# A change to a kernel

A Trainium2 kernel in raw Bass. Each change is traced through the code before it is run; then its result is given, and at the end why.

## The inputs

From the reference program:

~~~python
D_MODEL = 1024
BATCH = 1
SEQ = 1024
DEPTH = 2
N_MIXERS = 2
EPS = 1e-6
ATTN_HEADS = 16
ATTN_KV_HEADS = 4
ATTN_HEAD_DIM = D_MODEL // ATTN_HEADS
ATTN_GROUP = ATTN_HEADS // ATTN_KV_HEADS
WINDOW = 128
BLOCK = 128
ROPE_THETA = 500000.0
ROPE_DIM = ATTN_HEAD_DIM // 4
Q_W = ATTN_HEADS * ATTN_HEAD_DIM
KV_W = ATTN_KV_HEADS * ATTN_HEAD_DIM
MEM_LEN = 256
MEM_HEADS = 4
MEM_HEAD_DIM = 128
MEM_W = MEM_HEADS * MEM_HEAD_DIM
LRU_WIDTH = D_MODEL
LRU_BLOCKS = 8
LRU_BLOCK_DIM = LRU_WIDTH // LRU_BLOCKS
LRU_C = 8.0
CONV_WIDTH = 4
CONV_LEFT = (CONV_WIDTH - 1) // 2
ATTN_IN_W = Q_W + 2 * KV_W + MEM_W
LRU_IN_W = 2 * LRU_WIDTH + MEM_W
MIX_OUT_W = Q_W + MEM_W
D_FF = 4 * D_MODEL
NEG = -1e30
DEPTH_2 = 1
HEAD_DIM = 64
SB_HEADS = 8
SW_HEADS = 8
SW_KV_HEADS = 2
SB_WIDTH = SB_HEADS * HEAD_DIM
SW_WIDTH = SW_HEADS * HEAD_DIM
SW_KV_WIDTH = SW_KV_HEADS * HEAD_DIM
MIX_WIDTH = SB_WIDTH + SW_WIDTH
RMS_EPS = 1e-6
NEG_INF = -1e30
_drawn_inputs = setup_inputs
def setup_inputs(seed=0):
    out = dict(first_inputs(seed))
    for name, value in second_inputs(seed + 1).items():
        if name != "x":
            out[name + "_2"] = value
    return out
def setup_inputs(seed=0):
    import zlib
    import numpy as np
    out = dict(_drawn_inputs(seed))
    spreads = {}
    factors = {'mem_norm': 8.0,
     'attn_sinks': 8.0,
     'lru_ba': 8.0,
     'lru_bx': 8.0,
     'b_ada_2': 8.0,
     'norm_g_2': 8.0,
     'sinks_2': 64.0,
     'final_g_2': 27.767}
    for name, (base, spread) in spreads.items():
        noise = np.random.default_rng([zlib.crc32(name.encode()), seed]).standard_normal(out[name].shape)
        drawn = base * np.exp(spread * noise) if base else spread * noise
        out[name] = __import__('jax').numpy.asarray(drawn.astype(out[name].dtype))
    for name, factor in factors.items():
        out[name] = (out[name] * factor).astype(out[name].dtype)
    return out
~~~

## The kernel

This version passes the check below. Parts that the changes do not touch are left out, as marked.

~~~python
from contextlib import ExitStack
import numpy as np
import concourse.bass as bass
from concourse import mybir
F32 = mybir.dt.float32
F32R = mybir.dt.float32r
BF16 = mybir.dt.bfloat16
I32 = mybir.dt.int32
ALU = mybir.AluOpType
ACT = mybir.ActivationFunctionType
AX = mybir.AxisListType
KB = 1024
VEC = {}
def _vec_layout():
    at = 0
    for name, n in (("mix_norm0", 8), ("mix_norm1", 8), ("mlp_norm0", 8), ("mlp_norm1", 8), ("mem_norm", 8),
                    ("final_norm", 8), ("norm_g_2", 8), ("final_g_2", 8), ("conv_w", 32), ("conv_b", 8),
                    ("ba", 16), ("bx", 16), ("lam", 16), ("c", 8), ("b_ada", 24), ("sinks", 16), ("sinks2", 8)):
# ... lines 19 to 53 left out
    def barrier(self, engines=("pe", "act", "dve", "pool")):
# ... lines 55 to 87 left out
def program(nc, D, out, stop=None, dbg=None):
    ctx = ExitStack()
    with ctx:
        def sb(name, shape, dt=F32):
            return ctx.enter_context(nc.sbuf_tensor(name, shape, dt))
        Q = Queues(nc, ctx)
        def sem(name):
            return ctx.enter_context(nc.semaphore(name))
# ... lines 96 to 103 left out
        def A(o, i, f, *a, **kw):
            return act(lambda e: e.activation(o, i, f, **kw), *a)
        def TT(o, x, y, op, *a):
            return dve(lambda e: e.tensor_tensor(o, x, y, op), *a)
        def STT(o, x, s, y, op0, op1, *a):
            return dve(lambda e: e.scalar_tensor_tensor(out=o, in0=x, scalar=s, in1=y, op0=op0, op1=op1), *a)
# ... lines 110 to 113 left out
        NR, NS, LA = 4, 3, 2
        raw = sb("raw", [128, NR, 1024])
        wsp = sb("wsp", [128, NS, 2, 1024], F32R)
        H = sb("H", [128, 2, 8, 1024], F32R)
# ... lines 118 to 121 left out
        modT = sb("modT", [128, 24])
        sm = sb("sm", [128, 160])
        perm, ident, ones, invf = cf[:, 0:128], cf[:, 128:256], cf[:, 256:384], cf[:, 384:385]
        identb, maskL, maskR, maskD, zerob = (cb[:, i * 128:(i + 1) * 128] for i in range(5))
        PS = ctx.enter_context(nc.psum_tensor("PS", [128, 8, 512], F32))
        free = [[] for _ in range(8)]
        names = [0]
        def place(off, shape, dt=F32):
            names[0] += 1
            with ExitStack() as st:
                if off:
                    st.enter_context(nc.sbuf_tensor(f"pad{names[0]}", [128, int(off) // 4], F32))
                return st.enter_context(nc.sbuf_tensor(f"p{names[0]}", shape, dt))
        def V(name, i=0, n=1):
            return vec[:, VEC[name] + i:VEC[name] + i + n]
        def fz(ap):
            return ap.bitcast(F32)
        order = []
        def blocks(name, idx, pieces=8):
            for i in idx:
                order.append((name, i, pieces))
        blocks("kv0", range(8))
        blocks("kv1", range(8))
        blocks("in0", range(16))
        blocks("out0", range(12))
# ... lines 147 to 155 stand in the diff
            blocks("up1", range(4 * g, 4 * g + 4))
            blocks("dn1", range(4 * g, 4 * g + 4))
        blocks("in2", range(26))
        blocks("out2", range(8))
        s_raw = [sem(f"s_raw{i}") for i in range(NR)]
        loads, splits, uses = {}, {}, {}
        def load(b):
            if b >= len(order) or b in loads:
                return
            name, i, n = order[b]
            loads[b] = Q.dma(s_raw[b % NR], raw[:, b % NR, 0:n * 128], D[name][i, :, :],
                             splits.get(b - NR))
        def split(b):
            if b >= len(order) or b in splits:
                return
            load(b)
            n = order[b][2] * 128
            src = raw[:, b % NR, 0:n]
            h, l = wsp[:, b % NS, 0, 0:n], wsp[:, b % NS, 1, 0:n]
            o1 = A(h, src, ACT.Copy, loads[b], uses.get(b - NS), splits.get(b - NS))
            if order[b][0] in ("in1", "lruw"):
                o2 = pool(lambda e: e.tensor_tensor(l, src, fz(h), ALU.subtract), o1, uses.get(b - NS), loads[b],
                          splits.get(b - NS))
            else:
                o2 = TT(l, src, fz(h), ALU.subtract, o1, uses.get(b - NS), loads[b], splits.get(b - NS))
# ... lines 181 to 213 left out
        c_cb = A(cb[:, :], cb_raw[:, :], ACT.Copy, cbl)
        c_tri = A(triR[:, :, :].rearrange("p a b -> p (a b)"), tri_raw[:, :], ACT.Copy, tril)
        eps_ = 1e-6
        X = place(0, [128, 8, 1024])
        def mm(o, l, r, start, stop, *a, **kw):
            return pe(lambda e: e.matmul(o, l, r, start=start, stop=stop, **kw), *a)
        pair = [0]
        def take_pair():
            p = pair[0]
            pair[0] = (p + 1) % 4
            return p
        def project(name, count, K, rhs, evac, N=1024, first=None):
            later = first
            for n in range(count):
                p = take_pair()
                ps = PS[:, 2 * p:2 * p + 2, :].rearrange("p a b -> p (a b)")
                wait = [free[2 * p], free[2 * p + 1]]
                for k in range(K):
                    wh, wl, ready = piece(name)
                    rh, rl, ops = rhs(k)
                    for i, (w, r) in enumerate(((wh, rh), (wh, rl), (wl, rh))):
                        for c in range(0, N, 512):
                            m = min(512, N - c)
                            op = mm(ps[:, c:c + m], w, r[:, c:c + m], k == 0 and i == 0, k == K - 1 and i == 2,
                                    ready, ops, *wait)
                        wait = []
                    piece_done(op)
                if later:
                    later()
                fr, later = evac(n, p, ps[:, 0:N], op)
                free[2 * p] = free[2 * p + 1] = fr
            if later:
                later()
            return op
        def project_rows(name, C, T, lhs, evac):
            per = 512 // (128 * C)
            nb = T // per
            if nb % 2 == 0:
                ps_ = [take_pair() for _ in range(nb // 2)]
                banks = [b for p in ps_ for b in (2 * p, 2 * p + 1)]
            for x in banks:
                if per > 1:
                    mm(PS[:, x, :], zerob, cb[:, 0:512], True, False, c_cb, free[x], skip_group_check=True)
            for k in range(8):
# ... lines 258 to 266 left out
                for t in range(T):
                    x = banks[t // per]
                    dst = PS[:, x, (t % per) * n:(t % per) * n + n]
                    for i, (l, wi) in enumerate(((hh, 0), (hh, 1), (hl, 0))):
                        op = mm(dst, l[:, t * 128:t * 128 + 128], w[:, wi, :], per == 1 and k == 0 and i == 0,
                                k == 7 and i == 2, ready, ops, free[x] if k == 0 and per == 1 else None,
                                skip_group_check=per > 1)
                piece_done(op)
            view = [PS[:, banks[t // per], (t % per) * C * 128:(t % per + 1) * C * 128] for t in range(T)]
            fr = evac(view, op)
            for x in banks:
                free[x] = fr
        Hops = [None] * 8
        def Hk(k):
            return H[:, 0, k, :], H[:, 1, k, :], Hops[k]
        def prepare(k, src, g, *after):
            hh, hl = H[:, 0, k, :], H[:, 1, k, :]
            a = A(hh, src, ACT.Copy, *after, c_vec, scale=g)
            d = STT(hl, src, g, fz(hh), ALU.mult, ALU.subtract, a, *after)
# ... lines 286 to 288 left out
        class Stats:
            def __init__(self, acc, sqs, start=None):
                self.acc, self.sqs, self.used, self.op, self.start = acc, sqs, [start, start], None, start
            def add(self, k, src, *after, scale=1.0, every=False):
                if k == 0:
                    self.op = A(self.acc, src, ACT.Square, *after, self.start, scale=scale)
                    return
                sq = self.sqs[k % 2]
                a = A(sq, src, ACT.Square, *after, self.used[k % 2], scale=scale)
                if k < 7 or every:
                    self.op = self.used[k % 2] = TT(self.acc, self.acc, sq, ALU.add, a, self.op)
                else:
                    self.op = [self.op, a]
            def total(self, N=1024, one=False):
                p = take_pair()
                ps = PS[:, 2 * p:2 * p + 2, :].rearrange("p a b -> p (a b)")[:, 0:N]
                for c in range(0, N, 512):
                    m = min(512, N - c)
                    o = mm(ps[:, c:c + m], ones, self.acc[:, c:c + m], True, one, self.op, c_cf, free[2 * p],
                           free[2 * p + 1])
                    if not one:
                        o = mm(ps[:, c:c + m], ones, self.sqs[1][:, c:c + m], False, True)
                return p, ps, o
        def rsqrt(R, y, t, M, *after):
            N = M.shape[1]
            ends = []
            for c in range(0, N, 512):
                cs = slice(c, min(N, c + 512))
                ends.append(A(t[:, cs], M[:, cs], ACT.Ln, *after))
            for i, c in enumerate(range(0, N, 512)):
                cs = slice(c, min(N, c + 512))
                ends[i] = A(y[:, cs], t[:, cs], ACT.Exp, ends[i], scale=-0.5)
            for i, c in enumerate(range(0, N, 512)):
                cs = slice(c, min(N, c + 512))
                o = TT(t[:, cs], y[:, cs], y[:, cs], ALU.mult, ends[i])
                o = TT(t[:, cs], t[:, cs], M[:, cs], ALU.mult, o)
                o = TS(t[:, cs], t[:, cs], -0.5, 1.5, ALU.mult, ALU.add, o)
                ends[i] = TT(R[:, cs], y[:, cs], t[:, cs], ALU.mult, o)
            return ends
        def finish(st, R, M, y, t, N=1024):
            p, ps, o = st.total(N)
            m = TS(M, ps, 1.0 / 1024, eps_, ALU.mult, ALU.add, o)
            free[2 * p] = free[2 * p + 1] = [m]
            return rsqrt(R, y, t, M, m)
        bufs = {}
        def buf(off, N=1024):
            if (off, N) not in bufs:
                bufs[off, N] = place(off * KB, [128, N])
            return bufs[off, N][:, :]
        def to_parts(src, dst, count, *ready):
            for k in range(count):
                hh, hl = dst(k)[:2]
                a = A(hh, src(k), ACT.Copy, *ready)
                o = TT(hl, src(k), fz(hh), ALU.subtract, a, *ready)
            return [a, o]
        def attention_units(units, nkmax, off, scale, sink=None):
            Pb = place(off, [128, 2, 4, nkmax])
            PT = place(off + 8 * 4 * nkmax, [128, nkmax // 128, 512])
# ... lines 347 to 352 left out
            def scores(u, j):
                U = units[u]
                nk, hs = U["nk"], 2 * u + j
                if full:
                    b = 2 * (hs % 2)
                    S = PS[:, b:b + 2, 0:nk]
                    fr = free[b] + free[b + 1]
                else:
                    b = hs % 4
                    S = PS[:, b, :].rearrange("p (c k) -> p c k", c=2)[:, :, 0:nk]
                    fr = free[b]
# ... lines 364 to 369 left out
                if sink is not None:
                    sk = U["sink"][:, 2 * j:2 * j + 2]
                    o = STT(nb, mx, scale, sk, ALU.mult, ALU.max, o)
                    o = TS(nb, nb, -1.0, None, ALU.mult, None, o)
                    o2 = TT(es, sk, nb, ALU.add, o)
# ... lines 375 to 379 left out
                free[b] = [a]
                if full:
                    free[b + 1] = [a]
# ... lines 383 to 385 left out
            def normalise(x):
                u, j, nk, sm_, es, rc, a = x
                if sink is not None:
                    a = TT(sm_, sm_, es, ALU.add, a)
# ... lines 390 to 394 left out
            def turn(u, j):
                for kb in range(units[u]["nk"] // 128):
                    b = TB[kb]
                    for i in (2 * j, 2 * j + 1):
                        t_in = Pb[:, u % 2, i, kb * 128:(kb + 1) * 128]
                        t_out = PS[:, b, i * 128:(i + 1) * 128]
                        o = pe(lambda e, t_out=t_out, t_in=t_in: e.transpose(t_out, t_in, ident), probs[2 * u + j],
                               free[b])
# ... lines 403 to 405 left out
            def copies(u):
                pts[u] = []
                for kb in range(units[u]["nk"] // 128):
                    b, dst = TB[kb], PT[:, kb, :]
                    if kb % 2 == 0:
                        c = A(dst, PS[:, b, :], ACT.Copy, tdone[kb], pt_free[kb])
                    else:
                        c = dve(lambda e, dst=dst, b=b: e.tensor_copy(dst, PS[:, b, :]), tdone[kb], pt_free[kb])
                    free[b] = [c]
                    pts[u].append((dst, c))
            def values(u):
                U = units[u]
                ob = OB[(u // U.get("share", 1)) % len(OB)]
                o = U["pv"](pts[u], PS[:, ob, :], free[ob])
                for kb in range(U["nk"] // 128):
                    pt_free[kb] = o
                if "done" in U:
                    free[ob] = U["done"](PS[:, ob, :], o)
            n = len(units)
            pending = None
            for u in range(n + 2):
                for j in range(2):
                    x = scores(u, j) if u < n else None
                    if pending:
                        normalise(pending)
# ... lines 431 to 436 stand in the diff
                            copies(u - 1)
        MH = place(56 * KB, [128, 2, 8, 256], F32R)
        MHops = [None] * 8
        MHk = lambda k: (MH[:, 0, k, :], MH[:, 1, k, :], MHops[k])
        ln_exp()
        mst = Stats(buf(48, 256), [buf(49, 256), buf(50, 256)])
        for k in range(8):
            mst.add(k, MX[:, k, :], mloads[k // 2])
        MR = buf(51, 256)
        mr = finish(mst, MR, buf(52, 256), buf(53, 256), buf(54, 256), 256)
        mtmp = [buf(49, 256), buf(50, 256)]
        mused = [None, None]
        for k in range(8):
            o = STT(mtmp[k % 2], MX[:, k, :], V("mem_norm", k), MR, ALU.mult, ALU.mult, mr, mused[k % 2], c_vec)
            a = A(MH[:, 0, k, :], mtmp[k % 2], ACT.Copy, o)
            mused[k % 2] = TT(MH[:, 1, k, :], mtmp[k % 2], fz(MH[:, 0, k, :]), ALU.subtract, a)
            MHops[k] = [a, mused[k % 2]]
        mends = [a, mused[1], c_cb, c_tri]
        fillers = []
        def filler(n=1):
            for _ in range(min(n, len(fillers))):
                fillers.pop(0)()
# ... lines 459 to 469 left out
        def turns(shift):
            o = TS(kk, t2, 1.0 / TWO_PI, shift, ALU.mult, ALU.add, rope["t"])
            o = TS(kk, kk, MAGIC, None, ALU.add, None, o)
            rope["k"] = TS(kk, kk, MAGIC, None, ALU.subtract, None, o)
        def reduced(shift):
            o = STT(rr, kk, -C1, t2, ALU.mult, ALU.add, rope["k"], rope.get("sin"))
            o = STT(rr, kk, -C2, rr, ALU.mult, ALU.add, o)
            o = STT(rr, kk, -C3, rr, ALU.mult, ALU.add, o)
# ... lines 478 to 485 left out
        def softplus():
            lam = V("lam", 0, 16)
# ... lines 488 to 493 left out
            o = TT(z_, y_, t_, ALU.mult, o)
            o = TT(z2, z_, z_, ALU.mult, o)
            o = TS(s_, z2, 1.0 / 17, 1.0 / 15, ALU.mult, ALU.add, o)
            for d in (13, 11, 9, 7, 5, 3, 1):
                o = TT(s_, s_, z2, ALU.mult, o)
                o = TS(s_, s_, 1.0 / d, None, ALU.add, None, o)
            o = TT(s_, s_, z_, ALU.mult, o)
            o = TS(m_, lam, -1.0, 0.0, ALU.mult, ALU.max, o)
            o = STT(s_, s_, 2.0, m_, ALU.mult, ALU.add, o)
# ... lines 503 to 505 left out
            lamd["ready"] = TS(vec[:, hb:hb + 32], vec[:, hb:hb + 32], 0.5, None, ALU.mult, None, o)
        c4 = sm[:, 64:80]
        nc4 = sm[:, 80:96]
        fillers.append(softplus)
        x_box = {}
        def prepare0(k):
            if k == 0:
                x_box["st"] = Stats(buf(72), [buf(76), buf(92)], [rope["sin"], rope["r"]])
            prepare(k, X0[:, k, :], V("mix_norm0", k), xload[k])
            x_box["st"].add(k, X0[:, k, :], xload[k])
        fillers += [lambda k=k: prepare0(k) for k in range(8)]
        def mem_kv(l, MK, MV):
            ends = []
            def ev(n, p, ps, op):
                ends.append(A(MK[:, n, :], ps, ACT.Copy, op, *mends))
                filler(2)
                return [ends[-1]], None
            project(f"kv{l}", 4, 8, MHk, ev, N=256)
            def evv(views, op):
                for t, v in enumerate(views):
                    ends.append(A(MV[:, t, :], v, ACT.Copy, op, *mends))
                    filler()
# ... lines 528 to 534 stand in the diff
                for half in range(2):
                    def s(i, ps, fr, h=h, half=half):
                        t = half * 4 + i
                        return mm(ps, MQ[:, h, t * 128:(t + 1) * 128], MK[:, h, :], True, True, fr)
                    def pv(pts, ob, fr, h=h):
                        for kb, (pt, c) in enumerate(pts):
                            o = mm(ob, MV[:, kb, h * 128:(h + 1) * 128], pt, kb == 0, kb == 1, c, fr)
                        return o
                    def done(ob, o, h=h, half=half):
                        cs = slice(half * 512, half * 512 + 512)
                        hh, hl = MO[:, 0, h, cs], MO[:, 1, h, cs]
                        a = A(hh, ob, ACT.Copy, o, *mo_free)
# ... lines 547 to 552 stand in the diff
            for n in range(8):
                for kp in range(pairs):
                    kbs = [n + d for d in nbs if 0 <= n + d < 8]
                    for par in range(2):
                        rows = slice(64 * par, 64 * par + 64)
                        def s(i, ps, fr, n=n, kp=kp, kbs=kbs, par=par, rows=rows):
                            q = Qt[rows, kp * tiles + i, n * 128:(n + 1) * 128]
                            o = mm(ps, q, Kt[rows, kp, kbs[0] * 128:(kbs[-1] + 1) * 128], True, False, fr)
                            return bias(n, kbs, kp, par, i, ps)
                        def pv(pts, ob, fr, n=n, kp=kp, kbs=kbs, par=par):
                            for j, (pt, c) in enumerate(pts):
                                st = Vt[:, kbs[j], kp, 64 * par:64 * par + 128]
                                o = mm(ob, st, pt, par == 0 and j == 0, par == 1 and j == len(pts) - 1, c,
                                       fr if par == 0 else None)
                            return o
                        u = dict(nk=128 * len(kbs), s=s, pv=pv, sink=sinkv(kp, par), share=2)
                        if par == 1:
                            u["done"] = lambda ob, o, n=n, kp=kp: outf(n, kp, ob, o)
                        units.append(u)
            return units
        def out_proj(name, K, rhs, evac_op):
            st = Stats(buf(76), [buf(64), buf(68)])
# ... lines 575 to 578 left out
            return st, project(name, 8, K, rhs, ev)
# ... lines 580 to 582 left out
        def mlp(l, st, last_evac, extra=None):
# ... lines 584 to 593 left out
            for g in range(8):
                def up(n, p, ps, op):
                    d = TT(tb, ps, box["R"], ALU.mult, op, box["r"], used[0])
                    o = STT(qb, tb, 0.0, tb, ALU.max, ALU.mult, d, used[1])
                    used[0] = o
                    w = last.get("dn") or u_free
                    a2 = A(U[:, 0, n, :], qb, ACT.Copy, o, w)
                    used[1] = TT(U[:, 1, n, :], qb, fz(U[:, 0, n, :]), ALU.subtract, a2, w)
# ... lines 602 to 605 left out
                last["up"] = project(f"up{l}", 4, 8, Hk, up, first=hook if g == 0 else None)
# ... lines 607 to 610 left out
                def dn(n, p, ps, op, g=g):
                    last["dn"] = op
                    xl[n] = TT(X[:, n, :], X[:, n, :], ps, ALU.add, op, xl[n])
# ... lines 614 to 616 left out
                project(f"dn{l}", 8, 4, rhs, dn)
            return xl
        MK = place(0, [128, 4, 256])
        MV = place(4 * KB, [128, 2, 512])
        mem_kv(0, MK, MV)
# ... lines 622 to 632 left out
        MQ = place(64 * KB, [128, 4, 1024])
# ... lines 634 to 637 left out
        def columns(R, r):
            p = take_pair()
            for t in range(8):
                o = mm(PS[:, 2 * p, t:t + 1], R[0:1, t * 128:(t + 1) * 128], ones[0:1, 0:1], True, True, r,
                       free[2 * p])
            o = dve(lambda e: e.tensor_copy(Rc, PS[:, 2 * p, 0:8]), o)
            free[2 * p] = [o]
# ... lines 645 to 648 left out
        def qk(n, p, ps, op):
            dst = Qt[:, n, :] if n < 8 else Kt[:, n - 8, :]
            a = TT(dst, ps, R, ALU.mult, op, box["r"], rope_ready, *(x_read if n == 0 else []), *mk_sp)
            def later():
                p2 = take_pair()
                ps2 = PS[:, 2 * p2:2 * p2 + 2, :].rearrange("p a b -> p (a b)")
                for c in (0, 512):
                    o = mm(ps2[:, c:c + 512], perm, dst[:, c:c + 512], True, True, a, free[2 * p2], free[2 * p2 + 1])
                x = TT(t2, ps2, St, ALU.mult, o, t2_free[0])
                free[2 * p2] = free[2 * p2 + 1] = [x]
                y = TT(dst, dst, Ct, ALU.mult, a, o)
                t2_free[0] = TT(dst, dst, t2, ALU.add, y, x)
            return [a], later
        project("in0", 10, 8, Hk, qk, first=hook0)
        rc_op = columns(R, box["r"])
        def rows_to(Tv, by_rms, *after):
            def ev(views, op):
                ends = []
                for t, v in enumerate(views):
                    C = v.shape[1] // 128
                    src = v.rearrange("p (c a d) -> p c a d", c=C, a=2)
                    dst = Tv[:, t, :, :].rearrange("p c (a d) -> p c a d", a=3)[:, :, 0:3:2, :]
                    if by_rms:
                        ends.append(TS(dst, src, Rc[:, t:t + 1], None, ALU.mult, None, op, rc_op, *after))
                    elif (t * C // 4) % 2:
                        ends.append(A(dst, src, ACT.Copy, op, *after))
                    else:
                        ends.append(dve(lambda e, dst=dst, src=src: e.tensor_copy(dst, src), op, *after))
                return ends
            return ev
        project_rows("in0", 2, 8, Hk, rows_to(Vt, True, *kv_done))
        def by_R(T, R, r, *after):
            def ev(n, p, ps, op):
                return [TT(T[:, n, :], ps, R, ALU.mult, op, r, *after)], None
            return ev
        project("in0", 4, 8, Hk, by_R(MQ, R, box["r"], *kv_done))
        Q.barrier()
        def bias0(n, kbs, kp, par, i, ps):
            edges = [(kb, maskL if kb < n else maskR) for kb in kbs if kb != n]
            for j, (kb, m_) in enumerate(edges):
                c = kbs.index(kb) * 128
                o = mm(ps[:, c:c + 128], identb, m_, False, j == len(edges) - 1, c_cb)
            return o
        def out0(n, kp, ob, o):
            src = ob.rearrange("p (t q) -> p t q", t=4)
            cs = slice(n * 128, n * 128 + 128)
            hh, hl = H[:, 0, 4 * kp:4 * kp + 4, cs], H[:, 1, 4 * kp:4 * kp + 4, cs]
            a = A(hh, src, ACT.Copy, o)
            return [a, TT(hl, src, fz(hh), ALU.subtract, a, o)]
        def sinkv0(kp, par):
            c = 8 * kp + 4 * par
            return V("sinks", c, 4)
        attention_units(window_units(Qt, Kt, Vt, 2, 4, (-1, 0, 1), out0, bias0, sinkv0), 384, 80 * KB, 0.125, True)
        Q.barrier()
        MO = place(32 * KB, [128, 2, 4, 1024], F32R)
        mem_attention(MQ, MK, MV, MO, 80 * KB)
# ... lines 705 to 708 left out
        def MOk(k):
            return (H[:, 0, k, :], H[:, 1, k, :], None) if k < 8 else (MO[:, 0, k - 8, :], MO[:, 1, k - 8, :], None)
        st, o = out_proj("out0", 12, MOk, lambda n, ps, op: TT(X[:, n, :], X[:, n, :], ps, ALU.add, op, xl0[n]))
        for k in range(8):
            prepare(k, X[:, k, :], V("mlp_norm0", k), o)
        acc = place(80 * KB, [128, 3, 1024])
        ada_raw = place(92 * KB, [128, 1024])
        cond = sm[:, 96:104]
        ct = sm[:, 104:112]
        a = A(ct, V("c", 0, 8), ACT.Tanh, c_vec, scale=0.5)
        o = STT(cond, ct, 1.0, V("c", 0, 8), ALU.add, ALU.mult, a)
        cond_op = TS(cond, cond, 0.5, None, ALU.mult, None, o)
        s_ada = sem("s_ada")
        ada = dict(j=0, op=None, acc=[None] * 3)
        def ada_step():
            j = ada["j"]
            if j >= 24:
                return
            ada["j"] += 1
            k, t = divmod(j, 3)
            ld = Q.dma(s_ada, ada_raw[:, :], D["ada"][j, :, :], ada["op"], *(ends if j == 0 else []))
            if k == 0:
                o = TS(acc[:, t, :], ada_raw[:, :], cond[:, k:k + 1], None, ALU.mult, None, ld, cond_op)
            else:
                o = STT(acc[:, t, :], ada_raw[:, :], cond[:, k:k + 1], acc[:, t, :], ALU.mult, ALU.add, ld,
                        ada["acc"][t])
            ada["op"] = ada["acc"][t] = o
        sp1 = []
        st1 = []
# ... lines 738 to 753 stand in the diff
        MK = place(64 * KB, [128, 4, 256])
        MV = place(68 * KB, [128, 2, 512])
        R = buf(72)
        xcs = [buf(0), buf(92.5)]
        xs = place(4 * KB, [128, 2, 1024], F32R)
        G, gq = buf(12), buf(16)
        trs, tis, Tts, ats = (buf(20), buf(68)), (buf(24), buf(76)), (buf(28), buf(84.5)), (buf(64), buf(88.5))
        xbp = place(80 * KB, [128, 1027])
        L = dict(y=None)
        def hook1():
            L["R"], L["r"] = norm_of(st1[0])
            L["r"] = L["r"] + x_gone
        zp = [dve(lambda e: e.memset(xbp[:, 0:1], 0.0), mod_ready),
              dve(lambda e: e.memset(xbp[:, 1025:1027], 0.0), mod_ready)]
        y_free = Q.last("pe")
        def lru_x(n, p, ps, op):
            xc = xcs[n % 2]
            a = TT(xbp[:, 1:1025], ps, R, ALU.mult, op, L["r"], mod_ready, L.get("conv0"), L.get("conv"))
            b = A(xc, xbp[:, 0:1024], ACT.Identity, a, zp, L.get(("xc", n - 2)), scale=V("conv_w", n),
                  bias=V("conv_b", n))
            L["conv0"] = o = b
# ... lines 775 to 783 stand in the diff
            o = pool(lambda e: e.tensor_scalar(gq, gq, 0.044715, 1.0, ALU.mult, ALU.add), a)
            L["gq"] = pool(lambda e: e.tensor_tensor(gq, gq, G, ALU.mult), o, d)
            return [d], None
        def gates(n):
            gp = []
            for gi in range(4):
                p = take_pair()
                wh, wl, ready = piece("lruw")
                for i, (w, j) in enumerate(((wh, 0), (wh, 1), (wl, 0))):
                    for c in (0, 512):
                        op = mm(PS[:, 2 * p + c // 512, :], w, xs[:, j, c:c + 512], i == 0, i == 2, ready,
                                L["xs"], L["xsh"], free[2 * p], free[2 * p + 1])
                piece_done(op)
                d, i1 = gi // 2, (gi // 2) * 8 + n
                ps = PS[:, 2 * p:2 * p + 2, :].rearrange("p a b -> p (a b)")
                if gi % 2 == 0:
                    a = A(trs[d], ps, ACT.Tanh, op, L.get(("v", d)), L["r"], lam_ready, scale=0.5, bias=V("ba", i1))
                    L["tr"] = a
                else:
                    a = A(tis[d], ps, ACT.Tanh, op, L.get("h"), L["r"], scale=0.5, bias=V("bx", i1))
                    L[("o1", d)] = STT(tis[d], tis[d], 1.0, xcs[n % 2], ALU.add, ALU.mult, a, L["made"])
                    a3 = A(Tts[d], trs[d], ACT.Tanh, L["tr"], L.get(("u", d)), scale=c4[:, i1:i1 + 1],
                           bias=c4[:, i1:i1 + 1])
                    a4 = A(ats[d], trs[d], ACT.Exp, a3, L.get("h"), scale=nc4[:, i1:i1 + 1], bias=nc4[:, i1:i1 + 1])
                    a5 = A(trs[d], ats[d], ACT.Square, a4)
                    L[("a", d)] = a4
                    L[("v", d)] = STT(Tts[d], trs[d], 1.0, Tts[d], ALU.add, ALU.mult, a5)
                free[2 * p] = free[2 * p + 1] = [a]
            L["gates"] = op
            L[("xc", n)] = [L[("o1", 1)], L["xs"], L["xsh"]]
            a = A(gq, gq, ACT.Tanh, L["gq"], scale=0.7978845608028654)
            L["G"] = STT(G, gq, 1.0, G, ALU.add, ALU.mult, a)
            roots = [A(Tts[d], Tts[d], ACT.Sqrt, L[("v", d)], scale=0.25) for d in range(2)]
            for d in range(2):
                u = TT(tis[d], Tts[d], tis[d], ALU.mult, roots[d], L[("o1", d)])
                L[("u", d)] = u
                if d == 0:
                    dst, da, du = Y[:, n, :], ats[0], tis[0]
                else:
                    dst, da, du = tis[1][:, ::-1], ats[1][:, ::-1], tis[1][:, ::-1]
                L[("h", d)] = dve(lambda e, dst=dst, da=da, du=du: e.tensor_tensor_scan(
                    out=dst, data0=da, data1=du, initial=0.0, op0=ALU.mult, op1=ALU.add), u, L[("a", d)], y_free)
# ... lines 826 to 845 stand in the diff
        Hops[:] = [None] * 8
        st, o = out_proj("out1", 12, MOk, lambda n, ps, op: TT(X[:, n, :], X[:, n, :], ps, ALU.add, op, xl1[n]))
        for k in range(8):
            prepare(k, X[:, k, :], V("mlp_norm1", k), o)
        st2 = []
        def after1(n, o, up, u):
            if n == 0:
                st2.append(Stats(buf(76), [buf(64), buf(68)], u))
                st2.append(Stats(buf(80), [buf(84), buf(88)], u))
            st2[0].add(n, X[:, n, :], o, every=True)
            st2[1].add(n, X[:, n, :], o, scale=V("final_norm", n), every=True)
        mlp(1, st, after1)
        up1 = Q.last("pe")
        g2 = sm[:, 112:120]
        o = STT(g2, modT[:, 8:16], 1.0, V("norm_g_2", 0, 8), ALU.add, ALU.mult, mod_ready)
        g2_op = TT(g2, g2, V("final_norm", 0, 8), ALU.mult, o)
        R1, R2, M1, M, y, t = buf(72), buf(92), buf(88), buf(64), buf(68), buf(84)
        p, ps, o = st2[0].total(one=True)
        m = TS(M1, ps, 1.0 / 1024, eps_, ALU.mult, ALU.add, o, st2[1].op)
        free[2 * p] = free[2 * p + 1] = [m]
        p, ps, o = st2[1].total(one=True)
        m1 = TS(M1, M1, eps_, None, ALU.mult, None, m, o)
        m = STT(M, ps, 1.0 / 1024, M1, ALU.mult, ALU.add, o, m1)
        free[2 * p] = free[2 * p + 1] = [m]
# ... lines 870 to 872 left out
        for k in range(8):
            tmp = tm[k % 2]
            o = STT(tmp, X[:, k, :], g2[:, k:k + 1], R2, ALU.mult, ALU.mult, r12, g2_op, tused[k % 2])
            a = A(tmp, tmp, ACT.Identity, o, bias=modT[:, k:k + 1])
            a = A(H[:, 0, k, :], tmp, ACT.Copy, a, up1)
            tused[k % 2] = TT(H[:, 1, k, :], tmp, fz(H[:, 0, k, :]), ALU.subtract, a, up1)
# ... lines 879 to 882 left out
        for k in range(8):
            o = STT(X[:, k, :], X[:, k, :], V("final_norm", k), R1, ALU.mult, ALU.mult, r1, Hops[k])
            sp2.append(Q.dma(None, D["spill"][:, k, :], X[:, k, :], o, xl1[k]))
        SQ = place(32 * KB, [128, 4, 1024])
# ... lines 887 to 892 left out
        def copy_to(T, *after):
            def ev(n, p, ps, op):
                return [A(T[:, n, :], ps, ACT.Copy, op, *after)], None
            return ev
        project("in2", 4, 8, Hk, copy_to(SQ, up1))
        project("in2", 4, 8, Hk, copy_to(SK, up1))
        Q.add("act", None, *sv_free)
        project_rows("in2", 4, 8, Hk, rows_to(SV, False, *sv_free))
# ... lines 901 to 903 left out
        def gate_to(T):
            def ev(n, p, ps, op):
                t = gt[:, n % 2, :]
                a = A(t, ps, ACT.Tanh, op, gfree[n % 2], scale=0.5)
                o = STT(T[:, n, :], t, 1.0, ps, ALU.add, ALU.mult, a)
# ... lines 909 to 911 left out
        project("in2", 4, 8, Hk, gate_to(SG))
# ... lines 913 to 929 left out
        F = [dict() for _ in range(n_s)]
        got = lambda s, key: F[s].get(key) if s >= 0 else None
        def view(s):
            pr, hf, kb, par, top, grp = steps[s]
            c0 = max(0, kb - 4 * hf) * 128
            return (c0, PS[:, ZB[s % 4], c0:512], me[s % 3][:, c0:512], sps[:, s % 3, 0, c0:512],
                    sps[:, s % 3, 1, c0:512], tw[:, s % 3, c0:512], PS[:, AB[par], c0:512])
        def pe_scores(s):
# ... lines 938 to 940 left out
            if kb == top and par == 0:
                ob = OBK[grp % 2]
                mm(PS[:, ob, :], zerob, cb[:, 0:512], True, False, c_cb, free[ob], skip_group_check=True)
            o = mm(z, SK[rows, pr, kb * 128:(kb + 1) * 128], SQ[rows, pr, 512 * hf + c0:512 * hf + 512], True, False,
                   free[ZB[s % 4]], skip_group_check=True)
            if kb >= 4 * hf:
                o = mm(z[:, 0:128], identb, maskD, False, False, c_cb, skip_group_check=True)
            F[s]["qk"] = o
        def pe_cum(s):
            c0, z, m, sh, sl, t, ab = view(s)
            pr, hf, kb, par, top, grp = steps[s]
            if kb == top:
                F[s]["zero"] = mm(PS[:, AB[par], :], zerob, cb[:, 0:512], True, False, c_cb, free[AB[par]],
                                  skip_group_check=True)
            mm(z, triI, sh, False, False, F[s]["sh"], skip_group_check=True)
            F[s]["cum"] = mm(z, triI, sl, False, True, F[s]["sl"], skip_group_check=True)
        def pe_carry(s):
            c0, z, m, sh, sl, t, ab = view(s)
            if steps[s][2] > 0:
                mm(ab, onesN, sh, False, False, F[s]["add"], skip_group_check=True)
                F[s]["carry"] = mm(ab, onesN, sl, False, False, skip_group_check=True)
            else:
                free[AB[steps[s][3]]] = [F[s]["add"]]
                F[s]["carry"] = None
        def pe_values(s):
# ... lines 966 to 968 left out
            o = mm(PS[:, ob, c0:512], SV[:, kb, pr, 64 * par:64 * par + 128], t, False, False, F[s]["w"],
                   skip_group_check=True)
            F[s]["pv"] = o
            if kb == 0 and par == 1:
                cs = slice(512 * hf, 512 * hf + 512)
                free[ob] = [STT(SQ[:, pr, cs], PS[:, ob, :], 0.5, SG[:, pr, cs], ALU.mult, ALU.mult, o)]
        for s in range(n_s + 6):
# ... lines 976 to 981 left out
            if 0 <= v < n_s:
                c0, z, m, sh, sl, t, ab = view(v)
                o = STT(m, z, 0.125, m, ALU.mult, ALU.max, F[v]["ln"])
# ... lines 985 to 987 left out
            if 0 <= v < n_s:
                c0, z, m, sh, sl, t, ab = view(v)
                F[v]["sl"] = TT(sl, m, fz(sh), ALU.subtract, F[v]["sh"], got(v - 3, "carry"), got(v - 3, "cum"))
                pe_cum(v)
            v = s - 4
            if 0 <= v < n_s:
                c0, z, m, sh, sl, t, ab = view(v)
                F[v]["add"] = TT(t, t, ab, ALU.add, F[v]["zc"], got(v - 2, "carry"), F[v].get("zero"))
# ... lines 996 to 998 left out
                F[s]["min"] = TS(m, z, 0.125, 40.0, ALU.mult, ALU.min, F[s]["qk"], got(s - 3, "sl"), got(s - 3, "sh"))
            v = s - 1
            if 0 <= v < n_s:
                c0, z, m, sh, sl, t, ab = view(v)
                o = A(m, m, ACT.Exp, F[v]["min"])
                F[v]["ln"] = A(m, m, ACT.Ln, o, bias=1.0)
            v = s - 4
            if 0 <= v < n_s:
                c0, z, m, sh, sl, t, ab = view(v)
                F[v]["w"] = A(t, t, ACT.Exp, F[v]["add"], scale=0.125)
            v = s - 3
            if 0 <= v < n_s:
                c0, z, m, sh, sl, t, ab = view(v)
                F[v]["zc"] = A(t, z, ACT.Copy, F[v]["cum"], got(v - 3, "pv"))
                free[ZB[v % 4]] = [F[v]["zc"]]
        Q.barrier()
        WQ = place(48 * KB, [128, 4, 1024])
        WK = place(64 * KB, [128, 1, 1024])
        WV = place(68 * KB, [128, 8, 1, 192])
        WG = place(0, [128, 4, 1024])
        wb = place(74 * KB, [128, 8, 256], BF16)
        gt = place(88 * KB, [128, 2, 1024])
# ... lines 1021 to 1033 stand in the diff
            return mm(ps, identb, wb[:, hd, c:256], False, True, wbl)
# ... lines 1035 to 1045 stand in the diff
        Hops[:] = [None] * 8
        st, o = out_proj("out2", 8, Hk, lambda n, ps, op: STT(X[:, n, :], ps, modT[:, 16 + n:17 + n], X[:, n, :],
                                                              ALU.mult, ALU.add, op, xl3[n]))
        R, r = norm_of(st)
        s_out = sem("s_out")
        for k in range(8):
            o = STT(X[:, k, :], X[:, k, :], V("final_g_2", k), R, ALU.mult, ALU.mult, r)
            od = Q.dma(s_out, out[:, k, :], X[:, k, :], o)
        Q.add("sp", None, od, *sp1, *sp2, *mk_sp)
        assert at[0] == len(order), (at, len(order))
        block = ctx.enter_context(nc.Block())
        Q.emit(block)
def _pieces(W):
    K, N = W.shape
    P = W.reshape(K // 128, 128, N // 128, 128).transpose(2, 0, 1, 3).reshape(-1, 128, 128)
    return _pack(P)
def _pack(P, n=8):
    return np.ascontiguousarray(P.reshape(-1, n, 128, 128).transpose(0, 2, 1, 3).reshape(-1, 128, n * 128))
def _rows(W):
    K, N = W.shape
    return _pack(W.reshape(K // 128, 128, N // 128, 128).transpose(0, 2, 1, 3).reshape(-1, 128, 128))
def _down(W):
# ... lines 1068 to 1071 left out
def _constants():
# ... lines 1073 to 1081 left out
    cf = np.concatenate([perm, np.eye(128, dtype=np.float32), np.ones((128, 128), np.float32), invf], axis=1)
# ... lines 1083 to 1092 left out
def kernel(**inputs):
    import concourse.bacc as _bacc
    from concourse.bass_utils import run_bass_kernel_spmd as _run
    I = {k: np.asarray(v) for k, v in inputs.items()}
# ... lines 1097 to 1119 left out
    ada = I["w_ada_2"][0].reshape(8, 128, 3, 1024).transpose(0, 2, 1, 3).reshape(24, 128, 1024)
# ... lines 1121 to 1132 left out
    arrays = {
# ... lines 1134 to 1137 left out
        "out2": out2, "ada": ada,
# ... lines 1139 to 1153 left out
~~~

## The check

Each version is built for the chip and then run in the instruction-level simulator with its race detector on. The run must end, and the outputs must be finite and agree with the reference within bounds. A version can fail by a data race, a semaphore race, a deadlock, NaN or inf, wrong values, a read of memory that it has not written, or a refusal by the build. The simulator fills memory that was never written with NaN and refuses most reads of bytes that still belong to an earlier tile.

## Change 1, to the kernel above

~~~diff
--- before.py
+++ after.py
@@ -147,9 +147,10 @@
         for g in range(8):
             blocks("up0", range(4 * g, 4 * g + 4))
             blocks("dn0", range(4 * g, 4 * g + 4))
+        blocks("in1", [0, 1, 2])
         for n in range(8):
-            blocks("in1", [2 * n, 2 * n + 1])
             blocks("lruw", [n], 4)
+            blocks("in1", [x for x in (2 * n + 3, 2 * n + 4) if x < 16])
         blocks("in1", range(16, 20))
         blocks("out1", range(12))
         for g in range(8):
@@ -431,6 +432,8 @@
                     pending = x
                     if j == 1 and u >= 2:
                         values(u - 2)
+                    if j == 0 and u < n and "side" in units[u]:
+                        units[u]["side"]()
                     if 1 <= u <= n:
                         turn(u - 1, j)
                         if j == 1:
@@ -528,7 +531,8 @@
                 return ends[-2:]
             project_rows(f"kv{l}", 4, 2, MHk, evv)
             return ends
-        def mem_attention(MQ, MK, MV, MO, off, *mo_free):
+        def mem_attention(MQ, MK, MV, MO, off, side=None):
+            mo_free = []
             units = []
             tail = []
             for h in range(4):
@@ -547,6 +551,8 @@
                         d = TT(hl, ob, fz(hh), ALU.subtract, a, o, *mo_free)
                         return [a, d]
                     units.append(dict(nk=256, s=s, pv=pv, done=done))
+                    if side:
+                        units[-1]["side"] = lambda k=h + 4 * half: mo_free.extend(side(k))
             attention_units(units, 256, off, 128 ** -0.5)
         def window_units(Qt, Kt, Vt, pairs, tiles, nbs, outf, bias, sinkv):
             units = []
@@ -738,16 +744,18 @@
         def after0(n, o, up, u):
             if n == 0:
                 st1.append(Stats(buf(76), [buf(64), buf(68)], u))
+            if n == 1:
+                pp = take_pair()
+                for j in range(24):
+                    q = mm(PS[:, 2 * pp, j:j + 1], acc[:, j // 8, (j % 8) * 128:(j % 8) * 128 + 128], ones[:, 0:1], True, True,
+                           free[2 * pp], ada["acc"])
+                ada["mod"] = TT(modT[:, :], PS[:, 2 * pp, 0:24], V("b_ada", 0, 24), ALU.add, q)
+                free[2 * pp] = [ada["mod"]]
             sp1.append(Q.dma(None, D["spill"][:, n, :], X[:, n, :], o))
             prepare(n, X[:, n, :], V("mix_norm1", n), o, up)
             st1[0].add(n, X[:, n, :], o)
         mlp(0, st, after0, ada_step)
-        pp = take_pair()
-        for j in range(24):
-            o = mm(PS[:, 2 * pp, j:j + 1], acc[:, j // 8, (j % 8) * 128:(j % 8) * 128 + 128], ones[:, 0:1], True, True,
-                   free[2 * pp], ada["acc"])
-        mod_ready = TT(modT[:, :], PS[:, 2 * pp, 0:24], V("b_ada", 0, 24), ALU.add, o)
-        free[2 * pp] = [mod_ready]
+        mod_ready = ada["mod"]
         x_gone = sp1 + [h for k in range(8) for h in Hops[k]] + [st1[0].op[0], st1[0].op[1]]
         Y = place(32 * KB, [128, 8, 1024])
         MQ = place(0, [128, 4, 1024])
@@ -775,9 +783,11 @@
             for tap in (1, 2, 3):
                 o = STT(xc, xbp[:, tap:tap + 1024], V("conv_w", tap * 8 + n), xc, ALU.mult, ALU.add, o)
             L["conv"] = L["made"] = o
+            return [a], None
+        def lru_parts(n):
+            xc, o = xcs[n % 2], L["made"]
             L["xsh"] = A(xs[:, 0, :], xc, ACT.Copy, o, L.get("gates"))
             L["xs"] = TT(xs[:, 1, :], xc, fz(xs[:, 0, :]), ALU.subtract, L["xsh"], L.get("gates"))
-            return [a], None
         def lru_g(n, p, ps, op):
             d = TT(G, ps, R, ALU.mult, op, L["r"], L.get("y"))
             a = A(gq, G, ACT.Square, d, L.get("G"))
@@ -826,20 +836,22 @@
             o = pool(lambda e: e.tensor_tensor(Y[:, n, :], Y[:, n, :], tis[1], ALU.add), L[("h", 0)], L[("h", 1)])
             L["h"] = [L[("h", 0)], o]
             L["late"] = lambda: L.update(y=STT(Y[:, n, :], Y[:, n, :], 0.5, G, ALU.mult, ALU.mult, o, L["G"]))
+        project("in1", 1, 8, Hk, lambda _, p, ps, op: lru_x(0, p, ps, op), first=hook1)
+        lru_parts(0)
         for n in range(8):
-            project("in1", 1, 8, Hk, lambda _, p, ps, op, n=n: lru_x(n, p, ps, op), first=hook1 if n == 0 else None)
-            if n:
-                L["late"]()
             project("in1", 1, 8, Hk, lambda _, p, ps, op, n=n: lru_g(n, p, ps, op))
+            if n < 7:
+                project("in1", 1, 8, Hk, lambda _, p, ps, op, n=n: lru_x(n + 1, p, ps, op))
             gates(n)
-        L["late"]()
+            if n < 7:
+                lru_parts(n + 1)
+            L["late"]()
         project("in1", 4, 8, Hk, by_R(MQ, R, L["r"], L["y"], L["G"], L["gates"], L[("xc", 7)], L[("xc", 6)]))
         L["mk"] = [Q.dma(None, MK[:, :, :], D["mk"], *mk_sp, L["y"]), Q.dma(None, MV[:, :, :], D["mv"], L["y"])]
         Q.barrier()
-        h_ready = to_parts(lambda k: Y[:, k, :], Hk, 8)
         MO = place(32 * KB, [128, 2, 4, 1024], F32R)
         Q.add("pe", None, *L["mk"])
-        mem_attention(MQ, MK, MV, MO, 80 * KB, *h_ready)
+        mem_attention(MQ, MK, MV, MO, 80 * KB, lambda k: to_parts(lambda _: Y[:, k, :], lambda _: Hk(k), 1))
         ends = Q.barrier()
         ln_exp()
         xl1 = [Q.dma(None, X[:, k, :], D["spill"][:, k, :], sp1[k], *ends) for k in range(8)]
@@ -1021,13 +1033,14 @@
         gfree[:] = [None, None]
         wb_raw = place(80 * KB, [128, 8, 256])
         wbl = Q.dma(None, wb_raw[:, :, :], D["swb"], *Q.barrier())
-        wbl = A(wb[:, :, :], wb_raw[:, :, :], ACT.Copy, wbl)
         pool(lambda e: e.memset(WV[:, :, :, 64:128], 0.0))
         project("in2", 4, 8, Hk, copy_to(WQ))
+        wbl = A(wb[:, :, :], wb_raw[:, :, :], ACT.Copy, wbl)
         project("in2", 1, 8, Hk, copy_to(WK))
         project_rows("in2", 1, 8, Hk, rows_to(WV, False))
         project("in2", 4, 8, Hk, gate_to(WG))
         Q.barrier()
+        to_parts(lambda k: SQ[:, k, :], Hk, 4)
         def bias2(n, kbs, kp, par, i, ps):
             hd = 4 * par + i
             c = 0 if len(kbs) == 2 else 128
@@ -1035,11 +1048,13 @@
         def out2(n, kp, ob, o):
             cs = slice(n * 128, n * 128 + 128)
             src = ob.rearrange("p (t q) -> p t q", t=4)
-            return [STT(WQ[:, :, cs], src, 0.5, WG[:, :, cs], ALU.mult, ALU.mult, o)]
+            o = STT(WQ[:, :, cs], src, 0.5, WG[:, :, cs], ALU.mult, ALU.mult, o)
+            a = A(H[:, 0, 4:8, cs], WQ[:, :, cs], ACT.Copy, o)
+            TT(H[:, 1, 4:8, cs], WQ[:, :, cs], fz(H[:, 0, 4:8, cs]), ALU.subtract, a)
+            return [o]
         attention_units(window_units(WQ, WK, WV, 1, 4, (-1, 0), out2, bias2, lambda kp, par: V("sinks2", 4 * par, 4)),
                         256, 80 * KB, 0.125, True)
         Q.barrier()
-        to_parts(lambda k: SQ[:, k, :] if k < 4 else WQ[:, k - 4, :], Hk, 8)
         ends = Q.barrier()
         ln_exp()
         xl3 = [Q.dma(None, X[:, k, :], D["spill"][:, k, :], sp2[k], *ends) for k in range(8)]
~~~

### Trace

1. The diff, hunk by hunk.
 - Block order: `in1` 0, 1, 2 come first, then for each n `lruw` n followed by `in1` 2n+3 and 2n+4. This touches the `raw` and `wsp` slots by order index.
 - `attention_units`: a `side` callback runs at j == 0.
 - `mem_attention`: `mo_free` becomes a local list that grows. It guards `MO` at 32..64 KB.
 - `after0`: the 24 modulation matmuls move into output block n == 1, with one PSUM pair, `acc` at 80..92 KB, and `modT`.
 - `lru_x` is split, and `lru_parts` writes `xs`.
 - The LRU loop runs x(n+1) ahead of gates(n).
 - `Y` is converted to `H` inside the memory attention.
 - The `wb` conversion runs after the `WQ` projection.
 - `SQ` goes to `H` 0..3 before the last attention. `out2` writes `H` 4..7. The old conversion goes away.

2. Weight order. Consumption is x(0) = in1 0; g(0) = 1, x(1) = 2, lruw 0; g(1) = 3, x(2) = 4, lruw 1. The list reads 0, 1, 2, lruw0, 3, 4, lruw1. In the middle, n = 3 consumes 7, 8, lruw3, and the list after lruw2 gives 7, 8, then lruw3. At the end, n = 6 consumes 13, 14, lruw6 and n = 7 consumes 15, lruw7. The list gives lruw5, 13, 14, lruw6, 15 (16 is filtered by `x < 16`), lruw7. Then come 16..19. The orders agree, even blocks still feed x and odd blocks g, and the total is unchanged, so `assert at[0] == len(order)` keeps its count.

3. Modulation in `after0`. `project` holds pair p while evac runs, so does `take_pair()` hit it? It returns (p+1)%4, a different pair, and the matmuls wait `free[2 * pp]`. Then `free[2 * pp] = [ada["mod"]]` guards bank 2pp, and bank 2pp+1 keeps its older list. A later `project` waits on both. The result is named `q`, so the parameter `o` still reaches the spill and `prepare`. Each matmul writes its own column with start and stop. The Trainium skill says `first_mm` clears bits and not data, so the 24 columns survive.

4. Is `acc` complete at that moment? `ada_step` returns after 24 calls. Its call site inside `mlp` is in left-out lines, so the count before group 7 cannot be read off. The guard `if j >= 24: return` indicates more than 24 calls. One call per up block gives 32 (24 reached in group 5), and one per down block gives 64. Nothing printed shows a shortfall. The waits are on operations already emitted, so PE cannot wait on something behind it.

5. `mod_ready` is now earlier. Who leaned on it as an end-of-MLP marker? The `zp` memsets write `xbp` at 80 KB, 4108 bytes, which overlays `acc` alone among the printed tiles, and `mod_ready` follows the PE reads of `acc`. `xc` at 92.5 KB overlays `ada_raw`, whose last reader precedes `ada["acc"]`. `buf(0)` overlays `X`, guarded by `L["r"]` with `x_gone` (spills, Hops, stats), which DVE waits in `a` and ACT receives through `a`. `Y` overlays the 32..64 KB region, and the scan waits `y_free = Q.last("pe")`, now the last dn matmul. The Trainium skill states that matmuls complete in program order, so every earlier PE read in that region is finished too. `Tts[1]` and `ats[1]` in 84.5..92.5 KB follow gate matmuls, which are later on PE than the `acc` reads. All closed.

6. x(n+1) before gates(n): does `xc` get overwritten? x(1) writes `xcs[1]` while gates(0) reads `xcs[0]`. x(2) writes `xcs[0]` and waits `L.get(("xc", 0))`, set by gates(0) as o1(1), xs(0), xsh(0). In the middle, x(5) waits ("xc", 3), set in gates(3), which is before x(5) is emitted in iteration 4. x(7) waits ("xc", 5). In gates(n), `L["made"]` names the convolution of n+1. That is a DVE operation already ahead of the STT, and `xc` n was finished earlier: xsh(n) waited for it and the gate matmuls waited for xsh(n).

7. `xs` has one buffer. lru_parts(n+1) is called after gates(n), so its `L.get("gates")` is the last gate matmul of n. lru_parts(0) takes the None. Its region 4..12 KB overlays `X`, but xsh waits `made`, which descends from `L["r"]`. In gates(n), `L["xs"]` and `L["xsh"]` are still those of n, since lru_parts(n+1) has not run. `xbp` reuse waits `conv0` and `conv` as before.

8. `late` now runs at the end of the same iteration. lru_g(n+1) waits `L["y"]` before overwriting `G`, and its Square waits `L["G"]`. `late` takes `L["G"]` of n, since gates(n+1) has not run. The final MQ projection at 0..16 KB waits y, G, gates, xc 7 and xc 6, covering `xcs[0]`, `xs` and `G`. All edges point to earlier emitted operations, so no cycle appears.

9. `Y` against `MO`. `Y[k]` lies at 32+4k KB. `MO[0, h]` lies on `Y[h]` and `MO[1, h]` on `Y[h+4]`. Unit u = 2h+half calls `side` with k = h+4*half. For h = 0, `Y[0]` is converted at u = 0 and `Y[4]` at u = 1, while values(0) is called at u = 2, j = 1. For h = 2, k = 2 and 6 go at u = 4, 5, and values(4) at u = 6. For h = 3, the calls are at u = 6, 7 and values(6) at u = 8. `*mo_free` is expanded when `done` runs, so both the ACT and the DVE reader of each overlaid block are in the wait. Later `Y` blocks are not touched by earlier h. The barrier before it covers the writers of `Y` and the PE readers of `H`. The `k=` default binds correctly, and `Hk(k)` supplies both halves.

10. Layer-0 call: `mem_attention(MQ, MK, MV, MO, 80 * KB)` gets side None and an empty list, and its units have no `side` key. Window units have none either.

11. `wb`: 74..78 KB, beside `WV` ending at 74 KB. `wb_raw` at 80..88 KB is apart from `gt` at 88 KB, so nothing overwrites it before the ACT copy. A barrier stands between that copy and the attention tiles at 80 KB. `bias2` captures the reassigned `wbl`.

12. `SQ` to `H` 0..3 comes after the barrier that ends the in2 projections, the last PE readers of `H`. In `out2` the ACT copy waits the STT and the subtraction waits the copy. Shapes are [128, 4, 128] on all sides, and row 4+t receives `WQ[:, t]`, as the old `WQ[:, k - 4]` did. Only `o` reads the PSUM bank, so returning `[o]` frees it correctly. Two columns sets of different n are disjoint, so later scores do not read the changed `WQ`. The barriers that follow cover both `H` writers before out2, and `X` is reloaded only after `ends`. Two barriers in a row add only repeated waits as far as the printed code shows.

13. Weighing. No fault was found. The riskiest new access is the write of `MO` over `Y`, closed by `mo_free.extend(side(k))` running two units ahead of `done`. Next is the early read of `acc`, which rests on the left-out call site of `ada_step`. The forecast is that the version passes.

Verdict before the run: it passes the check (chance of passing: 88 in 100).

### Result

The version passed the check.

## Why change 1 passed

A near version failed with a data race:

~~~text
RaceCondition: Single-core race (core 0)
READ(p6) without proper synchronization with prior op WRITE(p6) which is DVE instruction #1121, but this READ is only synchronized with DVE instructions through #1119. The current op is SDMA packets on HWDGE queue of SP (qSPDynamicHW) engines 0,1,2,3,4,5,6,7,8,9,10,11,12,13,14,15 (#163 on engine 0).
Prior Instruction I-6731 : DVE TensorTensor wait:S[s_pe]>=376 out=[dt.float32@p6_set+1024:[[8192, 128], [1, 1024]]] in=[dt.float32@p6_set+1024:[[8192, 128], [1, 1024]], dt.float32@PS_set+1024:[[4096, 128], [1, 1024]]] op=AluOpType.add  update:S[s_dve]++1
[cut]
~~~

From that version to this one:

~~~diff
--- before.py
+++ after.py
@@ -748,7 +748,7 @@
                 pp = take_pair()
                 for j in range(24):
-                    o = mm(PS[:, 2 * pp, j:j + 1], acc[:, j // 8, (j % 8) * 128:(j % 8) * 128 + 128], ones[:, 0:1], True, True,
+                    q = mm(PS[:, 2 * pp, j:j + 1], acc[:, j // 8, (j % 8) * 128:(j % 8) * 128 + 128], ones[:, 0:1], True, True,
                            free[2 * pp], ada["acc"])
-                ada["mod"] = TT(modT[:, :], PS[:, 2 * pp, 0:24], V("b_ada", 0, 24), ALU.add, o)
+                ada["mod"] = TT(modT[:, :], PS[:, 2 * pp, 0:24], V("b_ada", 0, 24), ALU.add, q)
                 free[2 * pp] = [ada["mod"]]
             sp1.append(Q.dma(None, D["spill"][:, n, :], X[:, n, :], o))
~~~

The place most easily broken is the name `o` in `after0`. There `o` is the handle of the DVE add that wrote `X[:, n, :]`. After the modulation block, three consumers still use it: the spill `Q.dma(..., X[:, n, :], o)`, `prepare(n, X[:, n, :], ..., o, up)` and `st1[0].add(n, X[:, n, :], o)`. The passing version stores the matmul handle in `q`, so all three still wait for that add.

The near version wrote `o = mm(...)`. At n == 1 the spill then waited on PE matmuls that read `acc` and `ones` and write a free PSUM bank, and nothing among them follows the add. The message shows this: the write is a DVE add at `p6_set+1024` with 1024 elements, which is `X[:, 1, :]`. The reader is an SP-queue DMA, synchronized only through DVE #1119 while the write is #1121. Rebinding is the only difference between the versions.

The deciding rule comes from the code and the message: a reader on another engine must wait on the operation that wrote the bytes, or on one that follows its completion. The Trainium skill agrees that engines synchronize only through semaphores. The other moves hold too: `mo_free.extend(side(k))` collects the readers of `Y` before `done` writes `MO` over it, and `L.get("gates")` guards the single `xs`.

On a chip. No chip run of this version is shown, and a pass in the simulator leaves that open.

The trace in hindsight. The forecast was right. Step 3 decided it: "The result is named `q`, so the parameter `o` still reaches the spill and `prepare`" is exactly what the near version lacked. Step 9 closes the largest overlay: `Y[0]` and `Y[4]` are converted at u = 0 and 1, and `values(0)` comes at u = 2. One statement in step 5 is too narrow: `xbp` at 80 KB overlays not `acc` alone but also the earlier `Pb`, which both layer-0 attention calls place at 80 KB; `mod_ready` still comes after them, through the `acc` writes whose first load waits on `ends`. Step 4 rested on an inference about the call site of `ada_step`, which is left out; the pass settles that `acc` is complete when read, as far as the check goes. Step 13 ranked the `MO` and `acc` accesses as riskiest and left out the handle name, the only one a near version is shown to break.

To carry over. When a block is moved into a callback whose parameter is a completion handle, check every name the block assigns against the handles used after it. A rebound handle can turn a wait on the writer into a wait on an unrelated operation.
